# A change to a kernel

A Trainium2 kernel in Tile for eight cores. Each change is traced through the code before it is run; then its result is given, and at the end why.

## The inputs

From the reference program:

~~~python
D_MODEL = 1024
BATCH = 1
SEQ = 512
DEPTH = 2
DEC_BATCH = 1
DEC_SEQ = 256
PAST_LEN = 128
GRID_W = 64
HEAD_DIM = 64
D_FF = 2752
NORM_EPS = 1e-6
ROPE_THETA = 10000.0
Q_BLOCK = 128
NA_HEADS = 8
NA_WIN_ROWS = 8
NA_WIN_COLS = 16
MLA_HEADS = 8
MLA_Q_RANK = 384
MLA_KV_RANK = 256
MLA_NOPE_DIM = 64
MLA_ROPE_DIM = 32
MLA_V_DIM = 64
GQA_HEADS = 16
GQA_KV_HEADS = 4
N_EVEN = (DEPTH + 1) // 2
N_ODD = DEPTH // 2
NA_WIDTH = NA_HEADS * HEAD_DIM
AB_IN_WIDTH = 3 * NA_WIDTH + MLA_Q_RANK + MLA_KV_RANK + MLA_ROPE_DIM
AB_OUT_WIDTH = NA_WIDTH + MLA_HEADS * MLA_V_DIM
C_OUT_WIDTH = GQA_HEADS * HEAD_DIM
C_IN_WIDTH = C_OUT_WIDTH + 2 * GQA_KV_HEADS * HEAD_DIM
kernel_name = "hybrid_grid_encoder_na_mla_gqa"
_drawn_inputs = setup_float32
def setup_float32(seed: int = 0) -> dict:
    key = jax.random.key(0)
    ks = jax.random.split(key, 24)
    def dense(k, shape, fan_in):
        return jax.random.normal(k, shape, jnp.float32) * (fan_in ** -0.5)
    def gain(k, shape):
        return 1.0 + 0.02 * jax.random.normal(k, shape, jnp.float32)
    return {
        "x_prompt": jax.random.normal(ks[0], (BATCH, SEQ, D_MODEL), jnp.float32),
        "x_sample": jax.random.normal(ks[1], (DEC_BATCH, DEC_SEQ, D_MODEL), jnp.float32),
        "norm_ffn1": gain(ks[2], (DEPTH, D_MODEL)),
        "ffn1_wg": dense(ks[3], (DEPTH, D_MODEL, D_FF), D_MODEL),
        "ffn1_wu": dense(ks[4], (DEPTH, D_MODEL, D_FF), D_MODEL),
        "ffn1_wd": dense(ks[5], (DEPTH, D_FF, D_MODEL), D_FF),
        "norm_mix": gain(ks[6], (DEPTH, D_MODEL)),
        "ab_w_in": dense(ks[7], (N_EVEN, D_MODEL, AB_IN_WIDTH), D_MODEL),
        "ab_na_bias": 0.02 * jax.random.normal(ks[8], (N_EVEN, NA_HEADS, 2 * NA_WIN_ROWS - 1, 2 * NA_WIN_COLS - 1), jnp.float32),
        "ab_q_norm": gain(ks[9], (N_EVEN, MLA_Q_RANK)),
        "ab_w_uq": dense(ks[10], (N_EVEN, MLA_Q_RANK, MLA_HEADS * (MLA_NOPE_DIM + MLA_ROPE_DIM)), MLA_Q_RANK),
        "ab_kv_norm": gain(ks[11], (N_EVEN, MLA_KV_RANK)),
        "ab_w_ukv": dense(ks[12], (N_EVEN, MLA_KV_RANK, MLA_HEADS * (MLA_NOPE_DIM + MLA_V_DIM)), MLA_KV_RANK),
        "ab_w_out": dense(ks[13], (N_EVEN, AB_OUT_WIDTH, D_MODEL), AB_OUT_WIDTH),
        "c_w_in": dense(ks[14], (N_ODD, D_MODEL, C_IN_WIDTH), D_MODEL),
        "c_q_norm": gain(ks[15], (N_ODD, HEAD_DIM)),
        "c_k_norm": gain(ks[16], (N_ODD, HEAD_DIM)),
        "c_w_out": dense(ks[17], (N_ODD, C_OUT_WIDTH, D_MODEL), C_OUT_WIDTH),
        "norm_ffn2": gain(ks[18], (DEPTH, D_MODEL)),
        "ffn2_wg": dense(ks[19], (DEPTH, D_MODEL, D_FF), D_MODEL),
        "ffn2_wu": dense(ks[20], (DEPTH, D_MODEL, D_FF), D_MODEL),
        "ffn2_wd": dense(ks[21], (DEPTH, D_FF, D_MODEL), D_FF),
        "final_norm": gain(ks[22], (D_MODEL,)),
    }
def setup_float32(seed=0):
    import zlib
    import numpy as np
    out = dict(_drawn_inputs(seed))
    spreads = {}
    factors = {'norm_ffn1': 4.479,
     'norm_mix': 8.0,
     'ab_na_bias': 8.0,
     'ab_q_norm': 8.0,
     'ab_kv_norm': 8.0,
     'c_q_norm': 8.0,
     'c_k_norm': 8.0,
     'norm_ffn2': 5.111,
     'final_norm': 2.825}
    for name, (base, spread) in spreads.items():
        noise = np.random.default_rng([zlib.crc32(name.encode()), seed]).standard_normal(out[name].shape)
        drawn = base * np.exp(spread * noise) if base else spread * noise
        out[name] = __import__('jax').numpy.asarray(drawn.astype(out[name].dtype))
    for name, factor in factors.items():
        out[name] = (out[name] * factor).astype(out[name].dtype)
    return out
def setup_inputs():
    return {k: jnp.asarray(v).astype(jnp.bfloat16) for k, v in setup_float32(0).items()}
~~~

## The kernel

This version passes the check below. Parts that the changes do not touch are left out, as marked.

~~~python
import numpy as np
import ml_dtypes
import concourse.bass as bass
from concourse import mybir
BF = mybir.dt.bfloat16
F32 = mybir.dt.float32
HF = mybir.dt.float16
RF = mybir.dt.float32r
I32 = mybir.dt.int32
ALU = mybir.AluOpType
ACTF = mybir.ActivationFunctionType
AX = mybir.AxisListType
EPS = 1e-6
KT = 8
DFF = 344
FT = [(0, 128), (128, 128), (256, 88)]
ORD = (0, 2, 1)
ALL = ("core_a", "core_b", "hbm")
NEG = -1.0e30
def input_shard_spec():
    return {
        "x_prompt": (None, ALL, None),
        "x_sample": (None, ALL, None),
        "ffn1_wg": (None, None, ALL),
        "ffn1_wu": (None, None, ALL),
        "ffn1_wd": (None, ALL, None),
        "ffn2_wg": (None, None, ALL),
        "ffn2_wu": (None, None, ALL),
        "ffn2_wd": (None, ALL, None),
        "ab_na_bias": (None, ALL, None, None),
        "ab_w_uq": (None, None, ALL),
        "ab_w_ukv": (None, None, ALL),
        "c_w_out": (None, ALL, None),
    }
def _rope_angles(tok, rot):
    row = (tok // 64).astype(np.float32)
    col = (tok % 64).astype(np.float32)
    ad = rot // 2
    inv = np.float32(10000.0) ** (-np.arange(0, ad, 2, dtype=np.float32) / np.float32(ad))
    return np.concatenate([row[:, None] * inv, col[:, None] * inv], axis=-1)
def _chunk_tokens(c):
    r = np.arange(8)[:, None]
    j = np.arange(32)[None, :]
    if c < 2:
        return (64 * r + 32 * c + j).reshape(-1)
    return (32 * r + j).reshape(-1)
def _mla_tables():
    cq = np.zeros((128, 3, 256), np.float32)
    sq = np.zeros((128, 3, 256), np.float32)
    ck = np.zeros((128, 3, 256), np.float32)
    for c in range(3):
        ang = _rope_angles(_chunk_tokens(c), 32)
        cs, sn = np.cos(ang).T, np.sin(ang).T
        cc = np.concatenate([cs, cs], 0)
        ss = np.concatenate([sn, sn], 0)
        cq[:64, c] = 1.0
        cq[64:96, c] = cc
        cq[96:128, c] = cc
        sq[64:96, c] = ss
        sq[96:128, c] = ss
        ck[64:96, c] = cc
        ck[96:128, c] = ss
    return cq, sq, ck
def _gqa_tables():
    cs = np.zeros((128, 3, 256), np.float32)
    sn = np.zeros((128, 3, 256), np.float32)
    for c in range(3):
        ang = _rope_angles(_chunk_tokens(c), 64).T
        for o in (0, 64):
            cs[o:o + 32, c] = np.cos(ang)
            cs[o + 32:o + 64, c] = np.cos(ang)
            sn[o:o + 32, c] = np.sin(ang)
            sn[o + 32:o + 64, c] = -np.sin(ang)
    return cs, sn
def _half_swap():
    m = np.zeros((128, 128), np.float32)
    for o in (0, 64):
        for i in range(64):
            m[o + (i + 32) % 64, o + i] = 1.0
    return m
def _head_mean():
    m = np.zeros((128, 2), np.float32)
    m[:64, 0] = 1.0 / 64
    m[64:, 1] = 1.0 / 64
    return m
class Tasks:
    LAT = {"P": 0.12, "D": 0.14, "A": 0.2, "X": 0.7, "Z": 0.0}
    def __init__(self, slots):
        self.now = 0.0
        self.tasks = []
        self.ev = {}
        self.engine = {e: 0.0 for e in self.LAT}
        self.free = {t: [0.0] * n for t, n in slots.items()}
        self.n = 0
    def spawn(self, prio, gen):
        self.n += 1
        self.tasks.append([prio, self.n, gen, self.now, ("Z", 0.0)])
    def sig(self, name, lat=0.0):
        self.ev[name] = self.now + lat
    def rel(self, tag, lat=0.0):
        self.free[tag].append(self.now + lat)
    def _start(self, t):
        w = t[4]
        if isinstance(w, tuple) and w[0] == "w":
            e = self.ev.get(w[1])
            return None if e is None else max(t[3], e)
        if isinstance(w, tuple) and w[0] == "acq":
            f = self.free[w[1]]
            return max(t[3], min(f)) if f else None
        if w[0] == "alt":
            return max(t[3], min(self.engine[e] for e, _ in w[1:]))
        e = w[0] if isinstance(w, tuple) else w[0][0]
        return t[3] if e == "Z" else max(t[3], self.engine[e])
    def run(self):
        while self.tasks:
            best = None
            for t in self.tasks:
                st = self._start(t)
                if st is not None and (best is None or (st, t[0], t[1]) < best[0]):
                    best = ((st, t[0], t[1]), t)
            assert best, [(t[0], t[4], t[2].__name__) for t in self.tasks]
            now, t = best[0][0], best[1]
            w, back = t[4], None
            if isinstance(w, tuple) and w[0] == "acq":
                f = self.free[w[1]]
                f.remove(min(f))
            elif w[0] == "alt":
                d, back = min((max(t[3], self.engine[e]) + d, e) for e, d in w[1:])
                self.engine[back] = d
                now = d + self.LAT[back]
            elif not (isinstance(w, tuple) and w[0] == "w"):
                for e, d in [w] if isinstance(w, tuple) else w:
                    if e == "Z":
                        now += d
                    else:
                        now = max(now, self.engine[e]) + d
                        self.engine[e] = now
                        now += self.LAT[e]
            self.now = t[3] = now
            self.prio = t[0]
            try:
                t[4] = t[2].send(back)
            except StopIteration:
                self.tasks.remove(t)
def _na_mask():
    m = np.zeros((128, 2, 40), np.float32)
    for b in range(2):
        for j in range(32):
            col = 32 * b + j
            st = min(max(col - 8, 0), 48)
            for u in range(40):
                k = 24 * b + u
                if not (st <= k < st + 16):
                    m[j::32, b, u] = NEG
    return m
def kernel(tc, ins, outs):
    nc = tc.nc
    bf = ml_dtypes.bfloat16
    GROUPS = [list(range(8))]
    t_ident = nc.inline_tensor(np.eye(128, dtype=np.float32).astype(bf), name="c_ident")
    mcq, msq, mck = _mla_tables()
    t_mcq = nc.inline_tensor(mcq, name="c_mcq")
    t_msq = nc.inline_tensor(msq, name="c_msq")
    t_mck = nc.inline_tensor(mck, name="c_mck")
    gcs, gsn = _gqa_tables()
    t_gcs = nc.inline_tensor(gcs, name="c_gcs")
    t_gsn = nc.inline_tensor(gsn, name="c_gsn")
    t_swap = nc.inline_tensor(_half_swap().astype(bf), name="c_swap")
    t_ind = nc.inline_tensor(_head_mean().astype(bf), name="c_ind")
    t_mask = nc.inline_tensor(_na_mask(), name="c_mask")
    tpad = nc.dram_tensor("na_pad", [32, 15, 144], BF)
    from contextlib import ExitStack
    ET = mybir.EngineType
    with ExitStack() as es:
        W = es.enter_context(tc.tile_pool(name="w", bufs=1))
        WK = es.enter_context(tc.tile_pool(name="wk", bufs=2))
        PS = es.enter_context(tc.tile_pool(name="ps", bufs=2, space=bass.MemoryType.PSUM))
        es.enter_context(tc.manual_schedule(engines={ET.PE, ET.Activation, ET.DVE, ET.SP}))
        pid = nc.sync.partition_id()
        T = Tasks({"b": 6, "sm": 2, "act": 2, "xg": 3, "P": 4, "PT": 6, "att": 4, "pair": 3, "gq": 2, "fg": 1})
        sig, rel, spawn = T.sig, T.rel, T.spawn
        x_nat = WK.tile([96, 1024], BF, name="x_nat", tag="H1", bufs=1)
        nc.sync.dma_start(out=x_nat[0:64, :], in_=ins["x_prompt"][0])
        nc.sync.dma_start(out=x_nat[64:96, :], in_=ins["x_sample"][0])
        ident = W.tile([128, 128], BF, name="ident")
        nc.sync.dma_start(out=ident[:], in_=t_ident[:])
        g1_nat = W.tile([16, 128], BF, name="g1_nat")
        nc.scalar.dma_start(out=g1_nat[:], in_=ins["norm_ffn1"].rearrange("l (k p) -> (l k) p", p=128))
        wg, wu, wd = {}, {}, {}
        def ffn_views(i, l):
            wt = W.tile([128, 2 * KT * DFF + 3072], BF, name=f"wt{i}{l}", tag="wt", bufs=3)
            key = (i, l)
            wg[key] = wt[:, 0:KT * DFF].rearrange("p (k f) -> p k f", k=KT)
            wu[key] = wt[:, KT * DFF:2 * KT * DFF].rearrange("p (k f) -> p k f", k=KT)
            v = wt[:, 2 * KT * DFF:].rearrange("p (t d) -> p t d", t=3)
            wd[key] = [v[:, t] for t in range(3)]
            return v
        def load_gu(i, l, nm, dst, gate=None):
            if gate is not None:
                nc.vector.tensor_copy(out=dst[0:1, 0, 0:1], in_=gate)
            nc.sync.dma_start(out=dst, in_=ins[f"ffn{i}_{nm}"][l].rearrange("(k p) f -> p k f", p=128))
        def load_d(i, l, v, gate=None):
            if gate is not None:
                nc.vector.tensor_copy(out=v[0:1, 0, 0:1], in_=gate)
            nc.sync.dma_start(out=v[:, 0:2, :], in_=ins[f"ffn{i}_wd"][l, 0:256].rearrange("(t p) d -> p t d", p=128))
            nc.sync.dma_start(out=v[0:88, 2, :], in_=ins[f"ffn{i}_wd"][l, 256:344])
        wsg = WK.tile([128, KT, DFF], BF, name="wsg", tag="rv0", bufs=1)
        wsu = WK.tile([128, KT, DFF], BF, name="wsu", tag="rv1", bufs=1)
        wsd = WK.tile([128, 3, 1024], BF, name="wsd", tag="rv2", bufs=1)
        load_gu(1, 0, "wg", wsg[:])
        load_gu(1, 0, "wu", wsu[:])
        load_d(1, 0, wsd[:])
        wr = [W.tile([128, KT * DFF + 1024], RF, name=f"wr{i}", tag="wt", bufs=3) for i in range(2)]
        wr2 = W.tile([128, 1024], RF, name="wr2")
        wg[1, 0], wu[1, 0] = (t[:, 0:KT * DFF].rearrange("p (k f) -> p k f", k=KT) for t in wr)
        wd[1, 0] = [wr[0][:, KT * DFF:], wr[1][:, KT * DFF:], wr2[:]]
        g_nat = W.tile([63, 128], BF, name="g_nat")
        nc.sync.dma_start(out=g_nat[0:16, :], in_=ins["norm_ffn1"].rearrange("l (k p) -> (l k) p", p=128))
        nc.sync.dma_start(out=g_nat[16:32, :], in_=ins["norm_mix"].rearrange("l (k p) -> (l k) p", p=128))
        nc.sync.dma_start(out=g_nat[32:48, :], in_=ins["norm_ffn2"].rearrange("l (k p) -> (l k) p", p=128))
        nc.sync.dma_start(out=g_nat[48:56, :], in_=ins["final_norm"].rearrange("(k p) -> k p", p=128))
        nc.sync.dma_start(out=g_nat[56:59, :], in_=ins["ab_q_norm"].rearrange("l (k p) -> (l k) p", p=128))
        nc.sync.dma_start(out=g_nat[59:61, :], in_=ins["ab_kv_norm"].rearrange("l (k p) -> (l k) p", p=128))
        for i, nm in enumerate(("c_q_norm", "c_k_norm")):
            v = ins[nm][0:1, :].unsqueeze(1)
            nc.sync.dma_start(out=g_nat[61 + i:62 + i, :].rearrange("p (o f) -> p o f", o=2), in_=v.to_broadcast([1, 2, 64]))
        warm = W.tile([128, 2], F32, name="warm")
        nc.vector.memset(warm[:], 0.0)
        nc.scalar.activation(out=warm[:, 1:2], in_=warm[:, 0:1], func=ACTF.Tanh)
        ones = W.tile([128, 128], BF, name="ones")
        nc.vector.memset(ones[:], 1.0 / 1024.0)
        ones_f = W.tile([128, 128], F32, name="ones_f")
        nc.vector.memset(ones_f[:], 1.0 / 1024.0)
        l0 = W.tile([128, 8480], BF, name="l0", tag="wt", bufs=3)
        w_c = l0[:, 0:6144].rearrange("p (k f) -> p k f", k=KT)
        w_uq = l0[:, 6144:6432].rearrange("p (k f) -> p k f", k=3)
        w_uqa = l0[:, 6432:6816].rearrange("p (k f) -> p k f", k=3)
        w_uqb = l0[:, 6816:7200].rearrange("p (k f) -> p k f", k=3)
        w_ukv = l0[:, 7200:7456].rearrange("p (k f) -> p k f", k=2)
        w_abo = l0[:, 7456:8480]
        w_na = W.tile([128, KT, 192], RF, name="w_na")
        wsn = W.tile([128, KT, 192], BF, name="wsn", tag="wci")
        mtab = W.tile([128, 3, 3, 256], F32, name="mtab", tag="tab")
        mcq_t, msq_t, mck_t = mtab[:, 0], mtab[:, 1], mtab[:, 2]
        mask_t = W.tile([128, 2, 40], F32, name="mask_t")
        b_sb = W.tile([15, 128], BF, name="b_sb")
        g_bias = W.tile([128, 2, 12, 40], BF, name="g_bias")
        w_co = W.tile([128, 1024], BF, name="w_co")
        swap_m = W.tile([128, 128], BF, name="swap_m")
        ind_m = W.tile([128, 2], BF, name="ind_m")
        vnp = W.tile([80, 2, 4, 128], HF, name="vnp", tag="vp")
        vns = W.tile([80, 2, 2, 128], HF, name="vns", tag="vs")
        v_na = [[vnp[:, b] for b in range(2)], [vns[:, b] for b in range(2)]]
        v_ml = [W.tile([128, 4, 128], HF, name="v_mlp"), W.tile([128, 2, 128], HF, name="v_mls")]
        v_g = []
        kvw = [[W.tile([128, 8, 40], F32, name=f"kvw{b}", tag=f"kvw{b}") for b in range(2)],
               [W.tile([128, 4, 40], F32, name=f"kvws{b}", tag=f"kvws{b}") for b in range(2)]]
        k_ml = [W.tile([128, 512], F32, name="k_mlp", tag="kq0"), W.tile([128, 256], F32, name="k_mls", tag="kq1")]
        k_g = []
        nc.vector.memset(b_sb[:], 0.0)
        for t in v_na[0] + v_na[1]:
            nc.vector.memset(t[:, :, 64:128], 0.0)
        for t in v_ml:
            nc.vector.memset(t[:, :, 0:64], 0.0)
        nc.vector.memset(w_uqb[:, :, 0:64], 0.0)
        nc.vector.memset(w_c[:, :, 640:704], 0.0)
        xps = PS.tile([128, 8, 96], BF, name="xps", tag="b", bufs=6)
        for k in range(KT):
            nc.tensor.transpose(xps[:, k, :], x_nat[:, k * 128:(k + 1) * 128], ident[0:96, 0:96])
        xa = W.tile([128, 3, 8, 32], F32, name="xa")
        xT = [xa[:, c] for c in range(3)]
        gps = PS.tile([128, 16], BF, name="gps", tag="sm")
        nc.tensor.transpose(gps[:], g1_nat[:], ident[0:16, 0:16])
        gT1 = W.tile([128, 16], F32, name="gT1")
        ident_h = W.tile([128, 128], HF, name="ident_h")
        ident_f = W.tile([128, 128], F32, name="ident_f")
        gT = W.tile([128, 63], F32, name="gT")
        G_NORM = [gT1[:, 0:8], gT[:, 16:24], gT[:, 32:40], gT[:, 8:16], gT[:, 24:32], gT[:, 40:48], gT[:, 48:56]]
        w_ab = ins["ab_w_in"][0].rearrange("(k p) f -> p k f", p=128)
        def t_load_mix0():
            yield ("w", ("H", 0, ORD[2]))
            nc.vector.tensor_copy(out=w_c[0:1, 0, 0:1], in_=H[ORD[2]][0][0][0:1, 0, 0:1].bitcast(F32))
            nc.sync.dma_start(out=w_c[:, :, 0:640], in_=w_ab[:, :, 1536:2176])
            nc.sync.dma_start(out=w_c[:, :, 704:736], in_=w_ab[:, :, 2176:2208])
            for i in range(3):
                nc.sync.dma_start(out=wsn[:, :, 64 * i:64 * i + 64], in_=w_ab[:, :, bass.ds(pid * 64 + 512 * i, 64)])
            nc.sync.dma_start(out=w_uq, in_=ins["ab_w_uq"][0].rearrange("(k p) f -> p k f", p=128))
            nc.sync.dma_start(out=w_ukv, in_=ins["ab_w_ukv"][0].rearrange("(k p) f -> p k f", p=128))
            nc.sync.dma_start(out=b_sb[:, 48:79], in_=ins["ab_na_bias"][0, 0])
            nc.sync.dma_start(out=mask_t[:], in_=t_mask[:])
            tp_t = tpad[:, :, :].tensor
            nc.sync.dma_start(out=bass.AP(tp_t, 24, [[144, 15], [15 * 144 + 1, 32], [1, 79]]),
                              in_=b_sb[:, 24:103].unsqueeze(1).to_broadcast([15, 32, 79]))
            yield ("X", 7.6)
            nc.sync.dma_start(out=mcq_t, in_=t_mcq[:])
            nc.sync.dma_start(out=msq_t, in_=t_msq[:])
            nc.sync.dma_start(out=mck_t, in_=t_mck[:])
            nc.sync.dma_start(out=w_abo[0:64, :], in_=ins["ab_w_out"][0, bass.ds(pid * 64, 64), :])
            nc.sync.dma_start(out=w_abo[64:128, :], in_=ins["ab_w_out"][0, bass.ds(pid * 64 + 512, 64), :])
            g_raw = WK.tile([128, 2, 12, 40], BF, name="g_raw", tag="grs", bufs=1)
            for b in range(2):
                for i in range(4):
                    src = bass.AP(tp_t, (3 - i) * 144 + 63 - 8 * b, [[15 * 144, 32], [144, 12], [1, 40]])
                    nc.sync.dma_start(out=g_raw[32 * i:32 * i + 32, b], in_=src)
            yield ("D", 0.2)
            nc.vector.tensor_scalar(out=w_c[:, :, 736:752], in0=w_c[:, :, 720:736], scalar1=-1.0, scalar2=None, op0=ALU.mult)
            nc.vector.tensor_copy(out=w_c[:, :, 752:768], in_=w_c[:, :, 704:720])
            yield [("A", 0.5), ("D", 0.2), ("A", 0.3)]
            nc.scalar.copy(out=w_uqa[:, :, 0:96], in_=w_uq)
            nc.scalar.copy(out=w_uqa[:, :, 96:128], in_=w_uq[:, :, 64:96])
            for o in (64, 96):
                nc.vector.tensor_scalar(out=w_uqb[:, :, o:o + 16], in0=w_uq[:, :, 80:96], scalar1=-1.0, scalar2=None, op0=ALU.mult)
                nc.scalar.copy(out=w_uqb[:, :, o + 16:o + 32], in_=w_uq[:, :, 64:80])
            sig("w0", 0.5)
            yield ("A", 1.4)
            nc.scalar.copy(out=w_na[:], in_=wsn[:])
            sig("wn")
            yield ("X", 5.5)
            yield ("D", 1.14)
            for b in range(2):
                nc.vector.tensor_tensor(out=g_bias[:, b], in0=g_raw[:, b], in1=mask_t[:, b].unsqueeze(1).to_broadcast([128, 12, 40]), op=ALU.add)
            sig("bias")
        def t_gains():
            yield ("Z", 13.0)
            yield ("acq", "sm")
            yield [("P", 0.05), ("D", 0.4)]
            gp2 = PS.tile([128, 63], BF, name="gp2", tag="sm")
            nc.tensor.transpose(gp2[:], g_nat[:], ident[0:63, 0:63])
            nc.vector.tensor_copy(out=gT[:], in_=gp2[:])
            rel("sm")
            nc.vector.tensor_scalar(out=gT[:, 56:59], in0=gT[:, 56:59], scalar1=float((384 / 1024) ** 0.5 * 96 ** -0.5), scalar2=None, op0=ALU.mult)
            nc.vector.tensor_scalar(out=gT[:, 59:61], in0=gT[:, 59:61], scalar1=float((256 / 1024) ** 0.5), scalar2=None, op0=ALU.mult)
            nc.vector.tensor_scalar(out=gT[:, 61:62], in0=gT[:, 61:62], scalar1=0.125, scalar2=None, op0=ALU.mult)
        def t_load_rest():
            def gate(st, c):
                g = gates[st, c]
                return g.bitcast(F32) if st == 1 else g
            yield ("w", ("H", 1, ORD[2]))
            v = ffn_views(2, 0)
            yield ("D", 0.07)
            load_gu(2, 0, "wg", wg[2, 0], gate(1, ORD[2]))
            load_gu(2, 0, "wu", wu[2, 0])
            yield ("X", 4.2)
            yield ("w", ("C", ORD[2]))
            yield ("D", 0.07)
            load_d(2, 0, v, C[ORD[2]][0:1, 0, 0, 0:1])
            yield ("X", 2.2)
            yield ("w", ("H", 2, ORD[0]))
            v = ffn_views(1, 1)
            yield ("D", 0.07)
            load_gu(1, 1, "wg", wg[1, 1], gate(2, ORD[0]))
            yield ("X", 2.1)
            yield ("w", ("H", 2, ORD[1]))
            yield ("D", 0.07)
            load_gu(1, 1, "wu", wu[1, 1], gate(2, ORD[1]))
            yield ("X", 2.1)
            yield ("w", ("H", 2, ORD[2]))
            yield ("D", 0.07)
            load_d(1, 1, v, gate(2, ORD[2]))
            yield ("X", 2.2)
            qz.append(W.tile([128, 2, 512], HF, name="qzp", tag="kq0"))
            qz.append(W.tile([128, 2, 256], HF, name="qzs", tag="kq1"))
            v_g.append(W.tile([128, 4, 2, 128], HF, name="v_gp", tag="vp"))
            v_g.append(W.tile([128, 2, 2, 128], HF, name="v_gs", tag="vs"))
            k_g.append(W.tile([128, 512], HF, name="k_gp", tag="kvw0"))
            k_g.append(W.tile([128, 256], HF, name="k_gs", tag="kvws0"))
            yield ("D", 0.8)
            for t in v_g:
                nc.vector.memset(t[:], 0.0)
            yield ("D", 0.8)
            for t in qz:
                nc.vector.memset(t[64:128, 0, :], 0.0)
                nc.vector.memset(t[0:64, 1, :], 0.0)
            w_ci = W.tile([128, KT, 256], BF, name="w_ci", tag="wci")
            tb = W.tile([128, 2, 3, 256], F32, name="gtab", tag="tab")
            tg = W.tile([128, 2, 2, 3, 256], HF, name="gtabg", tag="tg")
            w_g.append(w_ci)
            gtab.append(tg)
            w_cr = ins["c_w_in"][0].rearrange("(k p) f -> p k f", p=128)
            kvh = pid // 2
            yield ("w", ("H", 3, ORD[0]))
            yield ("D", 0.07)
            nc.vector.tensor_copy(out=w_ci[0:1, 0, 0:1], in_=gate(3, ORD[0]))
            nc.sync.dma_start(out=w_ci[:, :, 0:128], in_=w_cr[:, :, bass.ds(pid * 128, 128)])
            nc.sync.dma_start(out=w_ci[:, :, 128:192], in_=w_cr[:, :, bass.ds(kvh * 64 + 1024, 64)])
            yield ("X", 2.1)
            yield ("w", ("H", 3, ORD[1]))
            yield ("D", 0.07)
            nc.vector.tensor_copy(out=w_ci[0:1, 0, 192:193], in_=gate(3, ORD[1]))
            nc.sync.dma_start(out=w_ci[:, :, 192:256], in_=w_cr[:, :, bass.ds(kvh * 64 + 1280, 64)])
            nc.sync.dma_start(out=tb[:, 0], in_=t_gcs[:])
            yield ("X", 1.9)
            yield ("w", ("H", 3, ORD[2]))
            yield ("D", 0.07)
            nc.vector.tensor_copy(out=tb[0:1, 1, 0, 0:1], in_=gate(3, ORD[2]))
            nc.sync.dma_start(out=tb[:, 1], in_=t_gsn[:])
            nc.sync.dma_start(out=w_co[:], in_=ins["c_w_out"][0])
            nc.sync.dma_start(out=swap_m[:], in_=t_swap[:])
            nc.sync.dma_start(out=ind_m[:], in_=t_ind[:])
            yield ("X", 2.0)
            for i in range(2):
                for h in range(2):
                    yield ("A", 0.75)
                    nc.scalar.activation(out=tg[:, h, i], in_=tb[:, h], func=ACTF.Copy, scale=gT[:, 61 + i:62 + i])
            sig("qz")
            for c, nm in ((0, "wg"), (1, "wu"), (2, "wd")):
                yield ("w", ("H", 4, ORD[c]))
                if c == 0:
                    v = ffn_views(2, 1)
                yield ("D", 0.07)
                if c < 2:
                    load_gu(2, 1, nm, (wg, wu)[c][2, 1], gate(4, ORD[c]))
                else:
                    load_d(2, 1, v, gate(4, ORD[c]))
                yield ("X", 2.1)
        w_g = []
        gtab, qz, gates = [], [], {}
        H, C, oTs = [None] * 3, [None] * 3, {}
        def exchange(c, out, in_, rearrange=None, repeat=None, nm=""):
            print("VT", nm + str(c).strip("c"), T.now)
            with tc.collective(replica_groups=GROUPS, shared_outs=[out[:]], sems=1, stream=f"s{c}") as cc:
                inc = cc.remote_dma_broadcast_einops(out[:], in_[:], remote_sem=cc.sems[0], rearrange=rearrange, repeat=repeat)
                cc.wait_inc(cc.sems[0], inc, acquire=[out[:]])
        def rsqrt(y, x, sfx, steps=2):
            t = WK.tile(list(x.shape), F32, name="nt" + sfx, bufs=1)
            yield ("D", 0.1)
            nc.vector.tensor_scalar(out=y.bitcast(I32), in0=x.bitcast(I32), scalar1=-0.5, scalar2=float(0x5F3759DF), op0=ALU.mult, op1=ALU.add)
            for _ in range(steps):
                yield ("D", 0.1)
                nc.vector.tensor_tensor(out=t[:], in0=y, in1=y, op=ALU.mult)
                yield ("D", 0.1)
                nc.vector.scalar_tensor_tensor(out=t[:], in0=x, scalar=-0.5, in1=t[:], op0=ALU.mult, op1=ALU.mult)
                yield ("D", 0.1)
                nc.vector.scalar_tensor_tensor(out=y, in0=t[:], scalar=1.5, in1=y, op0=ALU.add, op1=ALU.mult)
        MM = 0.131
        def copy(eng, out, in_):
            if eng == "A":
                nc.scalar.copy(out=out, in_=in_)
            else:
                nc.vector.tensor_copy(out=out, in_=in_)
        def mm_k(out, w_of, Hk):
            n, m = len(Hk), len(Hk[0])
            for k in range(n):
                if k * m % 8 == 0:
                    yield ("P", min(8, (n - k) * m) * MM)
                for i in range(m):
                    nc.tensor.matmul(out, lhsT=w_of(k), rhs=Hk[k][i], start=(k == 0 and i == 0), stop=(k == n - 1 and i == m - 1))
        def r8(ap):
            return ap.rearrange("p (r j) -> p r j", r=8)
        def t_xg(st, x, done, c):
            if st == 0:
                yield ("w", "g1")
            yield ("acq", "xg")
            yield ("D", 0.34)
            xg = WK.tile([128, 8, 32], F32, name="xg", bufs=3)
            nc.vector.tensor_tensor(out=xg[:], in0=x, in1=G_NORM[st].unsqueeze(2).to_broadcast([128, 8, 32]), op=ALU.mult)
            done.append(xg)
            sig(("xg", st, c))
        def norm_steps(st, c):
            x = xT[c]
            yield ("A", 0.31)
            sq = WK.tile([128, 8, 32], BF, name=f"sq{c}", bufs=1)
            nc.scalar.activation(out=sq[:], in_=x, func=ACTF.Square)
            T.now -= 0.5
            done = []
            spawn(-100, t_xg(st, x, done, c))
            T.now += 0.5
            yield ("acq", "sm")
            yield ("P", 0.22)
            ss = PS.tile([128, 32], F32, name="ss", tag="sm")
            for k in range(KT):
                nc.tensor.matmul(ss[:], lhsT=ones[:], rhs=sq[:, k, :], start=(k == 0), stop=(k == KT - 1))
            yield ("D", 0.1)
            rs = WK.tile([128, 32], F32, name=f"rs{c}", bufs=1)
            xe = WK.tile([128, 32], F32, name=f"xe{c}", bufs=1)
            nc.vector.tensor_scalar(out=xe[:], in0=ss[:], scalar1=EPS, scalar2=None, op0=ALU.add)
            rel("sm")
            yield from rsqrt(rs[:], xe[:], f"n{c}")
            yield ("w", ("xg", st, c))
            xg = done[0]
            yield from gather_steps(st, c, xg, rs[:])
            rel("xg")
        def gather_steps(st, c, xg, rs):
            split = st < 2
            rb = rs.unsqueeze(1).to_broadcast([128, 8, 32])
            yield ("D", 0.34)
            dt = RF if split else HF
            h = WK.tile([128, 8, 32], dt, name=f"h{c}", tag=f"h{c}", bufs=1)
            nc.vector.tensor_tensor(out=h[:], in0=xg[:], in1=rb, op=ALU.mult)
            if st == 6:
                yield from finish(c, h)
                return
            if st == 1:
                spawn(-50, t_mla_own(c, h))
            yield ("Z", 0.35)
            if st == 0 and c == ORD[0]:
                Hs = WK.tile([128, 2, 8, 4, 32], dt, name=f"H{c}", tag=f"H{c}", bufs=1)
                for i in range(2):
                    exchange(c if i == 0 else "x", Hs[:, i].rearrange("p r k j -> p r (k j)"), h[:, 4 * i:4 * i + 4].rearrange("p k j -> p (k j)"), repeat="R p f -> S p R f", nm="H")
                H[c] = [[Hs[:, k // 4, :, k % 4, :]] for k in range(KT)]
                yield ("X", 1.46)
                sig(("H", st, c))
                yield ("X", 1.46)
                return
            Hn = WK.tile([128, 8, 8, 32], dt, name=f"H{c}", tag=f"H{c}", bufs=1)
            exchange(c, Hn.rearrange("p r k j -> p r (k j)"), h.rearrange("p k j -> p (k j)"), repeat="R p f -> S p R f", nm="H")
            H[c] = [[Hn[:, :, k, :]] for k in range(KT)]
            yield ("X", 2.92 if split else 1.46)
            if st >= 1:
                gates[st, c] = Hn[0:1, 0, 0, 0:1]
            sig(("H", st, c))
        def t_post(st, c, send, scale):
            dt = send.dtype
            yield ("Z", 0.35)
            recv = WK.tile([128, 8, 256], dt, name=f"rv{c}", tag=f"rv{c}", bufs=1)
            exchange(c, recv, send.rearrange("p r k j -> p r (k j)"), rearrange="R p S f -> S p R f", nm="rv")
            yield ("X", 1.46 if dt == HF else 2.92)
            x = xT[c].rearrange("p k j -> p (k j)")
            if dt == HF:
                yield ("acq", "sm")
                yield ("P", 8 * MM)
                acc = PS.tile([128, 256], F32, name="acc", tag="sm")
# ... lines 523 to 537 left out
        def finish(c, h):
            yield ("acq", "b")
            yield ("P", 0.8)
            pp = PS.tile([32, 8, 128], HF, name="py", tag="b", bufs=6)
# ... lines 542 to 544 left out
            yn = WK.tile([32, 1024], BF, name=f"yn{c}", tag=f"H{c}", bufs=1)
# ... lines 546 to 549 left out
            Y = W.tile([32, 8, 1024], BF, name=f"Y{c}", tag="wt", bufs=3)
# ... lines 551 to 557 left out
        def t_evac(ps, send, d2, left, done):
            eng = yield ("alt", ("A", 0.48), ("D", 0.6))
            o = send[:, :, d2 * 2:d2 * 2 + 2, :].rearrange("p r d j -> p d r j")
            copy(eng, o, ps[:].rearrange("p d (r j) -> p d r j", r=8))
            rel("b")
            left.pop()
            if not left:
                sig(done)
        def down(w_of, rhs_of, nk, send, done):
            T.ev.pop(done, None)
            left = [0] * 4
            for d2 in range(4):
                yield ("acq", "b")
                yield ("P", 2 * nk * MM)
                ps = PS.tile([128, 2, 256], F32, name="dn", tag="b", bufs=6)
# ... lines 573 to 578 left out
        def t_act(ps, act, f, fn):
            yield ("A", 0.27)
            th = WK.tile([128, 256], F32, name="th", bufs=2)
            nc.scalar.activation(out=th[0:fn, :], in_=ps[0:fn, 0, :], func=ACTF.Tanh, scale=0.5)
            yield ("D", 0.34)
            ga = WK.tile([128, 256], F32, name="ga", bufs=2)
            nc.vector.scalar_tensor_tensor(out=ga[0:fn, :], in0=th[0:fn, :], scalar=1.0, in1=ps[0:fn, 0, :], op0=ALU.add, op1=ALU.mult)
            yield ("D", 0.34)
            nc.vector.tensor_tensor(out=act[0:fn, f, :], in0=ps[0:fn, 1, :], in1=ga[0:fn, :], op=ALU.mult)
            rel("b")
            if f == 2:
                sig(("act", id(act)))
        def t_ffn(st, c, key):
# ... lines 592 to 594 left out
            act = WK.tile([128, 3, 256], RF if st == 0 else HF, name="act", bufs=2)
            for f, (f0, fn) in enumerate(FT):
                yield ("acq", "b")
                ps = PS.tile([128, 2, 256], F32, name="gu", tag="b", bufs=6)
# ... lines 599 to 603 left out
            send = WK.tile([128, 8, 8, 32], F32 if st == 0 else HF, name=f"send{c}", tag=f"H{c}", bufs=1)
# ... lines 605 to 608 left out
        def t_out_proj(st, c, w):
            for a in range(2):
                yield ("w", ("o", st, c, a))
            send = WK.tile([128, 8, 8, 32], HF, name=f"send{c}", tag=f"H{c}", bufs=1)
            yield from down(lambda t, dt: w[:, dt * 128:(dt + 1) * 128], lambda t: oTs[st, c][:], 1, send, ("dn", st, c))
            spawn(-100, t_post(st, c, send, 1.0))
        def softmax_steps(S, nk, kt, kn, sc=None):
            w = nk / 512
            yield ("D", 0.1 + 0.5 * w)
            nm = WK.tile([128, 1], F32, name="nm", bufs=6)
# ... lines 619 to 624 left out
            P = WK.tile([128, 512], HF, name="P", bufs=4)
            l = WK.tile([128, 1], F32, name="l", bufs=6)
# ... lines 627 to 629 left out
            rl = WK.tile([128, 1], F32, name="rl", bufs=6)
# ... lines 631 to 635 left out
            pp = PS.tile([128, 4, 128], HF, name="pp", tag="b", bufs=6)
# ... lines 637 to 641 left out
            PT = WK.tile([128, 4, 128], HF, name="PT", bufs=6)
# ... lines 643 to 645 left out
        def t_mla_own(c, h):
            yield ("A", 0.31)
            hl = WK.tile([128, 2, 8, 32], HF, name="hl", bufs=2)
# ... lines 649 to 654 left out
            pl = PS.tile([128, 6, 32], F32, name="pc", tag="b", bufs=6)
# ... lines 656 to 660 left out
            sq = WK.tile([128, 5, 32], F32, name="sqc", bufs=2)
            nc.scalar.activation(out=sq[:], in_=pl[:, 0:5, :], func=ACTF.Square)
            yield ("A", 0.12)
            cT = WK.tile([128, 11, 32], HF, name=f"cT{c}", bufs=1)
            nc.scalar.copy(out=cT[:, 5, :], in_=pl[:, 5, :])
            yield ("D", 0.23)
            cg = WK.tile([128, 5, 32], F32, name="cg", bufs=2)
# ... lines 668 to 671 left out
            ss = PS.tile([128, 2, 32], F32, name="ssc", tag="sm")
# ... lines 673 to 676 left out
            rs = WK.tile([128, 2, 32], F32, name="rsc", bufs=2)
            xe = WK.tile([128, 2, 32], F32, name="xec", bufs=2)
# ... lines 679 to 690 left out
            C[c] = WK.tile([128, 8, 11, 32], HF, name=f"C{c}", tag=f"rv{c}", bufs=1)
# ... lines 692 to 695 left out
        def q0_tile(c):
            if c not in q0:
                if c < 2:
                    qa = WK.tile([128, 2, 256], F32, name="qna", tag="grs", bufs=1)
                    qb = WK.tile([128, 2, 256], F32, name="qml", tag="gxe", bufs=1)
                    q0[0], q0[1] = (qa[:, 0], qb[:, 0]), (qa[:, 1], qb[:, 1])
                    nc.vector.memset(qa[64:128], 0.0)
                else:
                    qa = WK.tile([128, 2, 256], F32, name="qs", tag="gk", bufs=1)
                    q0[2] = (qa[:, 0], qa[:, 1])
                    nc.vector.memset(qa[64:128, 0], 0.0)
            return q0[c]
        def t_na_proj(c):
# ... lines 709 to 712 left out
            ps = PS.tile([128, 2, 256], F32, name="qkv", tag="b", bufs=6)
# ... lines 714 to 734 left out
        def t_na_v(s):
# ... lines 736 to 738 left out
            for b in range(2):
                yield ("acq", "b")
                yield ("P", n * 0.13)
                pp = PS.tile([128, 4, 128], F32, name="ppv", tag="b", bufs=6)
# ... lines 743 to 749 left out
        def t_mla_proj(c):
# ... lines 751 to 755 left out
            ps = PS.tile([128, 2, 256], F32, name="mq", tag="b", bufs=6)
# ... lines 757 to 759 left out
            t1 = WK.tile([128, 256], F32, name="mt1", tag="th", bufs=2)
            t2 = WK.tile([128, 256], F32, name="mt2", tag="ga", bufs=2)
# ... lines 762 to 771 left out
            pk = PS.tile([128, 256], F32, name="mk", tag="b", bufs=6)
            yield from mm_k(pk[:], lambda k: w_ukv[:, k, :], [[C[c][:, :, 3 + k, :], C[c][:, :, 9 + k, :]] for k in range(2)])
            yield ("A", 0.5)
            kv = WK.tile([128, 256], HF, name="mkv", bufs=1)
# ... lines 776 to 782 left out
            pv = PS.tile([128, 2, 128], HF, name="pvm", tag="b", bufs=6)
# ... lines 784 to 790 left out
        def t_na_head(c, a, PTs):
# ... lines 792 to 799 left out
            S = PS.tile([128, 512], F32, name="Sna", tag="b", bufs=6)
# ... lines 801 to 805 left out
        def t_mla_head(c, a, PTs):
            s = 0 if c < 2 else 1
            nm = 512 if s == 0 else 256
            yield ("acq", "att")
            yield ("acq", "b")
            yield ("P", 1.05 * nm / 512)
            S = PS.tile([128, 512], F32, name="Sml", tag="b", bufs=6)
            nc.tensor.matmul(S[:, 0:nm], lhsT=q0[c][1][:, a * 128:a * 128 + 128], rhs=k_ml[s][:], start=True, stop=True)
            PTs[1] = yield from softmax_steps(S[:, 0:nm], nm, nm // 128, 128)
            rel("att")
            sig(("pt", 1, c, a, 1))
        def t_ab_attn(c, a):
# ... lines 818 to 822 left out
            if a == 0:
                oTs[1, c] = WK.tile([128, 256], HF, name=f"oT{c}", tag=f"oT{c}", bufs=1)
# ... lines 825 to 838 left out
            o = PS.tile([128, 128], F32, name="o", tag="sm")
# ... lines 840 to 854 left out
        def t_gqa_proj(c):
# ... lines 856 to 861 left out
            ps = PS.tile([128, 2, 256], F32, name="gp", tag="b", bufs=6)
# ... lines 863 to 865 left out
            sq = WK.tile([128, 2, 256], BF, name="gsq", bufs=2)
            nc.scalar.activation(out=sq[:], in_=ps[:], func=ACTF.Square)
            yield ("D", 0.6)
            y2 = WK.tile([128, 2, 256], HF, name="gy2", bufs=2)
            nc.vector.tensor_tensor(out=y2[:], in0=ps[:], in1=stab[:, :, c, :], op=ALU.mult)
            yield ("D", 0.6)
            y1 = WK.tile([128, 2, 256], HF, name="gy1", bufs=2)
            nc.vector.tensor_tensor(out=y1[:], in0=ps[:], in1=ctab[:, :, c, :], op=ALU.mult)
            yield ("A", 0.27)
            xb = WK.tile([128, 256], HF, name="gxb", bufs=2)
# ... lines 876 to 880 left out
            ss = PS.tile([128, 2, 2, 2], F32, name="gss", tag="sm")
# ... lines 882 to 885 left out
            rs = rsq[c] = WK.tile([128, 2, 2, 2], F32, name=f"gr{c}", bufs=1)
            xe = WK.tile([128, 2, 2, 2], F32, name="gx", bufs=2)
# ... lines 888 to 891 left out
            rot = PS.tile([128, 2, 256], F32, name="grot", tag="b", bufs=6)
# ... lines 893 to 899 left out
            dg = WK.tile([128, 2, 128], F32, name="gdg", bufs=2)
# ... lines 901 to 903 left out
            kr = WK.tile([64, 256], F32, name="gkr", bufs=2)
# ... lines 905 to 908 left out
            bc = PS.tile([128, 256], F32, name="gbc", tag="sm")
# ... lines 910 to 916 left out
        def t_gqa_v(c, xb):
# ... lines 918 to 920 left out
            pv = PS.tile([128, 2, 128], HF, name="pvg", tag="b", bufs=6)
# ... lines 922 to 929 left out
        def t_gqa_head(c, a, u, PTs):
            s, o = (0, c * 256) if c < 2 else (1, 0)
            nk = 512 if s == 0 else 256
            yield ("acq", "att")
            yield ("acq", "b")
            yield ("P", 0.26 * nk / 512)
            S = PS.tile([128, 512], F32, name="Sg", tag="b", bufs=6)
            nc.tensor.matmul(S[:, 0:nk], lhsT=qz[s][:, u, o + a * 128:o + a * 128 + 128], rhs=k_g[s][:], start=True, stop=True)
            PTs[u] = yield from softmax_steps(S[:, 0:nk], nk, nk // 128, 128, sc=rsq[c][:, 0, a, u:u + 1])
            rel("att")
            sig(("pt", 4, c, a, u))
        def t_gqa_attn(c, a):
# ... lines 942 to 945 left out
            if a == 0:
                oTs[4, c] = WK.tile([128, 256], HF, name=f"oT{c}", tag=f"oT{c}", bufs=1)
# ... lines 948 to 957 left out
            ops = PS.tile([128, 128], F32, name="o", tag="sm")
# ... lines 959 to 968 left out
        def t_start(c):
            yield ("D", 0.33)
            nc.vector.tensor_copy(out=xT[c], in_=xps[:, :, 32 * c:32 * c + 32])
            if c == ORD[0]:
                spawn(-90, t_gain1())
            yield from norm_steps(0, c)
        def t_gain1():
            yield ("D", 0.08)
            nc.vector.tensor_copy(out=gT1[:], in_=gps[:])
            sig("g1")
# ... lines 979 to 992 left out
        T.engine = {e: 4.95 for e in T.engine}
        for i, c in enumerate(ORD):
            spawn(-100 + i, t_start(c))
        spawn(-50, t_widen())
        spawn(-200, t_gains())
        spawn(-200, t_load_mix0())
        spawn(-200, t_load_rest())
        for i, c in enumerate(ORD):
            for st, key in ((0, (1, 0)), (2, (2, 0)), (3, (1, 1)), (5, (2, 1))):
                spawn(st * 10 + i, t_ffn(st, c, key))
# ... lines 1003 to 1015 left out
~~~

## The check

Each version is built for the chip and then run in the instruction-level simulator with its race detector on. The run must end, and the outputs must be finite and agree with the reference within bounds. A version can fail by a data race, a semaphore race, a deadlock, NaN or inf, wrong values, a read of memory that it has not written, or a refusal by the build. The simulator fills memory that was never written with NaN and refuses most reads of bytes that still belong to an earlier tile. Tile gives a tile its slot at its first write; tiles of one tag take their slots in the order in which the code first writes them, while other ready work may be reordered; a deadlock over slots is found when the kernel is built.

## Change 1, to the kernel above

~~~diff
--- before.py
+++ after.py
@@ -14,7 +14,7 @@
 KT = 8
 DFF = 344
 FT = [(0, 128), (128, 128), (256, 88)]
-ORD = (0, 2, 1)
+ORD = (2, 0, 1)
 ALL = ("core_a", "core_b", "hbm")
 NEG = -1.0e30
 def input_shard_spec():
@@ -316,6 +316,7 @@
             nc.scalar.copy(out=w_na[:], in_=wsn[:])
             sig("wn")
             yield ("X", 5.5)
+            yield ("w", ("H", 1, ORD[0]))
             yield ("D", 1.14)
             for b in range(2):
                 nc.vector.tensor_tensor(out=g_bias[:, b], in0=g_raw[:, b], in1=mask_t[:, b].unsqueeze(1).to_broadcast([128, 12, 40]), op=ALU.add)
~~~

### Trace

1. Hunk 1: `ORD` goes from (0, 2, 1) to (2, 0, 1). It steers the order in which tasks are spawned, the split first gather, and the gates `H[ORD[i]]`, `gates[st, ORD[i]]` and `C[ORD[2]]`. Hunk 2: `t_load_mix0` gains a wait for ("H", 1, ORD[0]) = ("H", 1, 2) before the two adds that read `g_raw` (tag `grs`, one slot) and write `g_bias`.

2. What is a `yield ("w", ...)`? `Tasks.run` chooses emission order at build time; no chip semaphore is added. A never-signalled event would trip `assert best`. ("H", 1, 2) is signalled by `gather_steps(1, 2)`, downstream of stage 0's FFN on chunk 2. That needs `wr`, `wr2` and `gT`, none of which comes from the last part of `t_load_mix0`. Its `sig("w0", 0.5)` and `sig("wn")` precede the new wait, so projections are not held. No emission cycle shows.

3. Tag `grs` has one slot: `g_raw` first, then `qna` from `q0_tile(c)` with c < 2, whose first write is a DVE memset. Can that memset be emitted before the adds that last read `g_raw`? If so, DVE would wait on its own later instruction. The adds become ready at H(1,2), or later if the X estimate of 5.5 is still running, under priority -200. At equal DVE start times -200 wins. Chunk 2's own call takes the other branch, `tag="gk"`, and leaves `grs` alone. Chunk 0 needs H(1,0), expected behind chunk 2 by a stage-0 FFN: 3 x 16 x 0.131 + 4 x 6 x 0.131, about 9.4 on PE. With chunk 0 first, this wait would have met `qna` at the same event; with chunk 2 first there is a margin. The exact waits in `t_na_proj` are left out.

4. First gather: `if st == 0 and c == ORD[0]` now builds `Hs` under tag H2. Its bytes are 2*8*4*32*4 = 8192 per partition, equal to `Hn` 8*8*32*4. Streams are `s2` and `sx`; `Hs[:, k // 4, :, k % 4, :]` yields [128, 8, 32] for every k from 0 through 4 to 7. `t_start(2)` copies `xps[:, :, 64:96]`, written by the eight transposes, and also spawns `t_gain1`, so `g1` is signalled.

5. Gates: `H[ORD[2]][0][0]` is still chunk 1, which takes the `Hn` path, and ("H", 0, 1) is awaited first. `C[ORD[2]]` is also still chunk 1. `gates[2, 2]`, `gates[3, 2]` and `gates[4, 2]` are each set before their H signal, and each waits on that signal. Shapes and dtypes do not depend on c.

6. Tag `wt`, three slots: l0, wr0, wr1, then wt20, wt11, wt21, then three Y. wt20 starts at H(1,1) and wt11 at H(2,2), onto slots whose stage-0 readers should be done. wt21 starts at H(4,2) and needs l0's slot. `t_load_rest` reaches that only after H(2,1), which follows chunk 1's stage-1 output projection. The last Y is still chunk 1's, by spawn order.

7. Does the sample now run so far ahead that it reads FFN weights before their load is emitted? `wg[2, 0]` is named at H(1,1), `wu[1, 1]` loads at H(2,0), and `wd[1, 1]` at H(2,1). Chunk 2 may enter attention about 19 ahead of H(1,1), but it must do projections, two tiles of attention, output projection, exchange, norm and gather, competing with stage-0 FFN tasks of lower priority number. From H(2,2) to H(3,2) lies another FFN of about 9.4 plus two exchanges and a norm, roughly 20; `wd[1, 1]` is read some 6 later still. Prompt attention needs H(1,1) and finishes in a comparable time. The wait lines of `t_ffn` are left out, so this margin cannot be closed exactly; no printed line shows it crossed.

8. `v_g`, `qz`, `k_g` reuse `vp`, `vs`, `kq0`, `kq1`, `kvw0`, `kvws0` after H(2,1). Chunk 1 remains last and the sample's readers move earlier, so these releases become easier.

9. Added neighbours on DVE: the two adds run between other DVE work. Tile orders `g_bias` against its readers, and `sig("bias")` follows them in emission. No operand changes.

10. Weighing: values are independent of chunk order, and no printed line yields a cycle. The riskiest access is the `qna` memset over `g_raw`, closed by chunk 2's `tag="gk"` branch with priority -200. The residual doubt is step 7's emission margin. The forecast is a pass.

Verdict before the run: it passes the check (chance of passing: 64 in 100).

### Result

The version passed the check.

## Why change 1 passed

A near version deadlocked:

~~~text
concourse.bass_interp.DeadlockException: Deadlock detected!
Tile C1_1289 (needed by I-1291, InstRemoteDMABroadcastHostgenTriggerAnt from kernel.py::422) is waiting for a slot of tag 'rv1' of pool 'wk' (bufs=1); all of that tag's slots are held by rv1_835.
Tile qna_789 (needed by I-791, InstMemset from kernel.py::703) is waiting for a slot of tag 'grs' of pool 'wk' (bufs=1); all of that tag's slots are held by g_raw_393.
If the tiles on a line above must be live at the same time, raise bufs= for their tag or give some of them another tag.
[cut]
~~~

From that version to this one:

~~~diff
--- before.py
+++ after.py
@@ -15,5 +15,5 @@
 DFF = 344
 FT = [(0, 128), (128, 128), (256, 88)]
-ORD = (0, 2, 1)
+ORD = (2, 0, 1)
 ALL = ("core_a", "core_b", "hbm")
 NEG = -1.0e30
~~~

The place most easily broken is tag `grs`, which `bufs=1` gives one slot. `g_raw` takes it first, and its last readers are the two adds writing `g_bias[:, b]`. The next tile is `qna`, written first by `nc.vector.memset(qa[64:128], 0.0)`. Under the manual schedule both run on DVE in emitted order, so a memset emitted before the adds waits for a slot that only later DVE instructions can free.

The added `yield ("w", ("H", 1, ORD[0]))` delays emission of the adds. In the near version `ORD[0]` is 0: the awaited event is the gather of the chunk whose `q0_tile` call creates `qna`. Its message fits this, though it names no event: `qna_789` waits for `grs`, held by `g_raw_393`. The `C1_1289` line, held up by `rv1_835`, is likely a consequence of the stalled DVE.

Here `ORD = (2, 0, 1)` makes the awaited event chunk 2's gather. Chunk 2 enters the `else` branch of `q0_tile` and takes `tag="gk"`. `qna` appears only with chunk 0 or 1, whose stage-1 gather is expected later, and the pass bears out that the adds come first. The rule, that a slot goes to the next tile only after the earlier one's last access, is how Tile releases tiles, and the message shows `qna` waiting while `g_raw` holds the slot; the emitted order is read from the code and the two results. The call site in `t_na_proj` is left out.

On a chip. No chip run of this version is shown, and a pass in the simulator leaves that open.

The trace in hindsight. The forecast was right. Step 3 decided it: it found the single `grs` slot, the `gk` branch, and that with chunk 0 first the wait meets `qna` at the same event, which is the near version's deadlock. Recounted: 48 x 0.131 + 24 x 0.131 = 9.43, and 2\*8\*4\*32\*4 = 8\*8\*32\*4 = 8192 bytes.

Step 10 leans on "priority -200" beside the branch; the near version kept that priority and still deadlocked, so the branch together with the chunk order is what protects.

Steps 3 and 7 rested on left-out lines of `t_na_proj` and `t_ffn`, and their time margins were estimates. The pass settles step 7's doubt for this schedule: no weight was read before its load.

To carry over. When a change delays the emission of the last reader of a one-slot tag behind an event, check that the next tile of that tag cannot be first written on the same engine ahead of that reader, as it can be when the same event releases both; task priority alone did not ensure it here.
